# A change to a kernel

A Trainium2 kernel in Tile. Each change is traced through the code before it is run; then its result is given, and at the end why.

## The inputs

From the reference program:

~~~python
D_MODEL = 1024
BATCH = 1
SEQ = 512
DEPTH = 2
D_PLE = 256
D_LRU = 3 * D_MODEL // 4
D_RET = 3 * D_MODEL // 4
D_SGU = D_MODEL // 2
D_MIX = D_LRU + D_RET + D_SGU
LRU_BLOCKS = 8
LRU_BLOCK_DIM = D_LRU // LRU_BLOCKS
CONV_WIDTH = 4
LRU_C = 8.0
RET_HEADS = 6
RET_HEAD_DIM = D_RET // RET_HEADS
RET_CHUNK = 128
ROPE_BASE = 10000.0
SGU_GROUPS = 4
SGU_GROUP_DIM = D_SGU // SGU_GROUPS
SGU_CHUNK = 128
D_IN = 2 * D_LRU + 4 * D_RET + 3 * D_SGU
EPS = 1e-6
kernel_name = "hymba_lru_retention_sgu_trunk"
_first_inputs = setup_inputs
_narrow_inputs = setup_inputs
~~~

The reference program's inputs, by name, type and shape:

~~~text
x: float32 [1, 512, 1024]
p: float32 [2, 1, 512, 256]
positions: int32 [1, 512]
mix_norm: float32 [2, 1024]
w_in: float32 [2, 1024, 6144]
lru_conv_w: float32 [2, 4, 768]
lru_conv_b: float32 [2, 768]
lru_w_a: float32 [2, 8, 96, 96]
lru_b_a: float32 [2, 768]
lru_w_x: float32 [2, 8, 96, 96]
lru_b_x: float32 [2, 768]
lru_lambda: float32 [2, 768]
ret_norm: float32 [2, 768]
sgu_ln_g: float32 [2, 512]
sgu_ln_b: float32 [2, 512]
sgu_w_s: float32 [2, 4, 128, 128]
sgu_b_s: float32 [2, 4, 128]
w_out: float32 [2, 2048, 1024]
ple_norm: float32 [2, 1024]
w_ple_gate: float32 [2, 1024, 1024]
w_ple_proj: float32 [2, 256, 1024]
final_norm: float32 [1024]
~~~

## The kernel

This version passes the check below.

~~~python
from collections import deque
from contextlib import ExitStack
import numpy as np
import concourse.bass as bass
import concourse.tile as tile
from concourse import mybir
from concourse._compat import with_exitstack
F32 = mybir.dt.float32
F32R = mybir.dt.float32r
I32 = mybir.dt.int32
AF = mybir.ActivationFunctionType
ALU = mybir.AluOpType
P = 128
DM, S, DEPTH = 1024, 512, 2
KD = DM // P
NH, DH = 6, 128
D_LRU, D_RET, D_SGU = 768, 768, 512
RET_DECAY = 1.0 - 2.0 ** (-5.0 - np.arange(6))
CHUNK_DECAY = [float(x) for x in RET_DECAY**128]
OFF = {"xl": 0, "gl": 768, "q": 1536, "k": 2304, "v": 3072, "gr": 3840, "u": 4608, "vs": 5120, "gs": 5632}
EPS = 1e-6
LB, NB = 96, 8
LRU_GROUPS = [(0, 1), (2, 3), (4, 5), (6, 7)]
FAST = (("W11", "x11", "X"), ("W21", "x12", "Z"), ("Ta", "u1", "Y"), ("Tc", "v2", "X"), ("Tb", "v3", "X"), ("W22", "u4", "Y"), ("Td", "x22", "X"))
FIRST = ("W11", "W21", "Ta")
RSQRT_MAGIC = 1597463007.0
ROUND = 12582912.0
V_MIX, V_PLE, V_FIN, V_CW, V_CB, V_BA, V_BX, V_LAM, V_RN = 0, 16, 32, 40, 88, 100, 116, 132, 148
V_LG, V_LB, NVEC = 160, 168, 176
LOOK = 4
WARM = 11
def plan():
    out = []
    for l in range(DEPTH):
        out += [(l, "in", OFF["xl"] + P * f, 1024) for f in range(6)]
        out += [(l, "fast", (name, c), 1024) for name, _, _ in FAST for c in range(2)]
        lg = [(l, "lg", g, 2 * LB * len(LRU_GROUPS[g])) for g in range(4)]
        for c in range(4):
            if c % 2 == 1:
                out += [lg[c // 2]]
            out += [(l, "in", OFF["u"] + P * c, 1024), (l, "in", OFF["gs"] + P * c, 1024)]
        out += [(l, "osg", 0, 1024), (l, "osg", 1, 1024), lg[2], (l, "osg", 2, 1024), (l, "osg", 3, 1024), lg[3]]
        for h in range(NH):
            if h == 4:
                out += [(l, "inv", (OFF["v"] + P * h, kh), 1024) for kh in range(2)]
            out += [(l, "in", OFF[n] + P * h, 1024) for n in ("k", "q", "gr")]
        out += [(l, "in", OFF["gl"] + P * f, 1024) for f in range(6)]
        for f in range(0, 8, 2):
            out += [(l, "oret", f, 768), (l, "oret", f + 1, 768), (l, "olru", f, 768), (l, "olru", f + 1, 768)]
        out += [(l, "p", 0, 1024)]
        for f in range(8):
            out += [(l, "gate", P * f, 1024)]
            if f % 4 == 0:
                out += [(l, "pp", f // 4, 1024)]
    return out
def blocks_of(chunk):
    l, kind, idx, n = chunk
    if kind != "fast":
        return [chunk]
    return [(l, "quad", (q, idx[1]), n) for q in {"Ta": ("W12",), "Tc": ("W22",), "Tb": ("W12", "W22"), "Td": ("W21",)}.get(idx[0], idx[:1])]
def stored():
    return list(dict.fromkeys(b for chunk in plan() for b in blocks_of(chunk)))
def rows(chunk):
    return LB if chunk[1] == "lg" else P
SLOTS = [
    {"y": range(0, 16), "uy": range(16, 32), "v": range(36, 40), "vs": range(32, 36), "xc": range(16, 20), "sgu": range(22, 30), "v45": (30, 31),
     "ret": list(range(22, 30)) + list(range(32, 36)), "lru": list(range(36, 40)) + list(range(16, 22)) + [30, 31], "p": range(32, 36)},
    {"y": range(16, 32), "uy": range(0, 16), "v": range(36, 40), "vs": range(32, 36), "xc": range(0, 4), "sgu": range(6, 14), "v45": (14, 15),
     "ret": list(range(6, 14)) + list(range(32, 36)), "lru": list(range(36, 40)) + list(range(0, 6)) + [14, 15], "p": range(0, 4)},
    {"y": range(0, 0)},
]
@with_exitstack
def trunk(ctx, tc, a):
    nc = tc.nc
    cp = ctx.enter_context(tc.tile_pool(name="cp", bufs=1))
    wp = ctx.enter_context(tc.tile_pool(name="wp", bufs=4))
    tp = ctx.enter_context(tc.tile_pool(name="tp", bufs=2))
    ps = ctx.enter_context(tc.tile_pool(name="ps", bufs=4, space=bass.MemoryType.PSUM))
    V, SC, G, T = nc.vector, nc.scalar, nc.gpsimd, nc.tensor
    def f32(t):
        return t.bitcast(F32)
    def slot_tiles(slots, name):
        return [cp.tile([P, S], F32, tag=f"a{s}", name=f"{name}{i}") for i, s in enumerate(slots)]
    def act_tiles(slots, name):
        t = [cp.tile([P, S], F32R, tag=f"a{s}", name=f"{name}{i}") for i, s in enumerate(slots)]
        return list(zip(t[0::2], t[1::2]))
    chunks = plan()
    at, offs = 0, {}
    for b in stored():
        offs[b] = at
        at += rows(b) * b[3]
    st = {"raw": 0, "cv": 0, "use": 0}
    raws, ready, sums = {}, {}, {}
    def halves(i, n):
        return [slice(0, n // 2), slice(n // 2, n)] if i < 2 else [slice(0, n)]
    def source(b):
        return a["wall"][offs[b] : offs[b] + rows(b) * b[3]].rearrange("(p c) -> p c", p=rows(b))
    def after(i):
        l, kind, idx, n = chunks[i]
        before = {"Ta": "W11", "Tc": "Ta", "Td": "Tc"}.get(idx[0]) if kind == "fast" else None
        return chunks.index((l, kind, (before, idx[1]), n)) if before else -1
    def emit_raw():
        i = st["raw"]
        l, kind, idx, n = chunks[i]
        m = rows(chunks[i])
        running = kind == "fast" and idx[0] in ("W11", "Ta", "Tc", "Td")
        if after(i) >= 0:
            r = sums[idx[1]]
        elif running:
            r = sums[idx[1]] = wp.tile([P, 1024], F32, tag="rawq", name=f"rawq{i}", bufs=2)
        else:
            r = wp.tile([P, 1024], F32, tag="raw", name=f"raw{i}")
        for k, b in enumerate(blocks_of(chunks[i])):
            if k or after(i) >= 0:
                G.dma_start(out=r, in_=source(b), accum_op=ALU.add)
            else:
                for c in halves(i, n):
                    nc.sync.dma_start(out=r[:m, c], in_=source(b)[:, c])
        raws[i] = r
        st["raw"] += 1
    def emit_cv():
        i = st["cv"]
        l, kind, idx, n = chunks[i]
        r = raws.pop(i)
        if kind == "p":
            x = act_tiles(SLOTS[l]["p"], f"p{l}_")
            for k in range(2):
                SC.copy(x[k][0], r[:, S * k : S * k + S])
                V.tensor_sub(x[k][1], r[:, S * k : S * k + S], f32(x[k][0]))
            ready[i] = x
        else:
            hi = wp.tile([P, 1024], F32R, tag="whi", name=f"whi{i}")
            lo = wp.tile([P, 1024], F32R, tag="wlo", name=f"wlo{i}")
            m = rows(chunks[i])
            for c in halves(i, n):
                if i < 2:
                    V.tensor_copy(hi[:m, c], r[:m, c])
                else:
                    SC.copy(hi[:m, c], r[:m, c])
                if kind == "in" and idx < OFF["gl"] and i > 3:
                    SC.activation(lo[:m, c], r[:m, c], AF.Copy, scale=-1.0)
                    G.dma_start(out=lo[:m, c], in_=source(chunks[i])[:, c], accum_op=ALU.add)
                else:
                    V.tensor_sub(lo[:m, c], r[:m, c], f32(hi[:m, c]))
            ready[i] = (hi, lo)
        st["cv"] += 1
    def prefetch(upto):
        while st["cv"] < min(upto, len(chunks)):
            while st["raw"] < min(st["cv"] + 3, len(chunks)) and after(st["raw"]) < st["cv"]:
                emit_raw()
            emit_cv()
    def take(l, kind, idx):
        i = st["use"]
        assert chunks[i][:3] == (l, kind, idx), (chunks[i], l, kind, idx)
        prefetch(i + 1)
        st["use"] += 1
        return ready.pop(i)
    bg = deque()
    side = []
    def step(pe, evict=None, look=LOOK, n_bg=3, pre=None):
        prefetch(st["use"] + look)
        pe()
        for e in side:
            e[0] -= 1
        while side and side[0][0] <= 0:
            side.pop(0)[1]()
        for _ in range(min(n_bg, len(bg))):
            bg.popleft()()
        if pre:
            pre()
        if evict:
            evict()
    def drain():
        while bg:
            bg.popleft()()
    def mm3(out, wh, wl, xh, xl, first, last, more=False):
        T.matmul(out, wh, xh, start=first, stop=False, skip_group_check=more)
        T.matmul(out, wh, xl, start=False, stop=False, skip_group_check=more)
        T.matmul(out, wl, xh, start=False, stop=last, skip_group_check=more)
    def bank(tag="mm", bufs=4, shape=(P, S), name="acc"):
        return ps.tile(list(shape), F32, tag=tag, name=name, bufs=bufs)
    cst = cp.tile([P, 4], F32, name="cst")
    V.memset(cst[:, 0:1], float(np.float32(np.pi / 2)))
    V.memset(cst[:, 1:2], 1e-34)
    SC.activation(cst[:, 2:3], cst[:, 0:1], AF.Square)
    vec = cp.tile([P, NVEC], F32, name="vec")
    nc.scalar.dma_start(out=vec, in_=a["vecs"])
    hT = cp.tile([P, KD, S], F32, name="hT")
    for d in range(KD):
        nc.sync.dma_start(out=hT[:, d, :], in_=a["xT"][:, d, :])
        if d < 2:
            emit_raw()
    spt = tp.tile([P, S], F32, tag="r0", name="spt")
    lam, *sp_tmp = [spt[:, 2 * NB * i : 2 * NB * i + 2 * NB] for i in range(5)]
    nc.sync.dma_start(out=lam, in_=a["vecs"][:, V_LAM : V_LAM + 2 * NB])
    ident = cp.tile([P, P], F32, name="ident")
    nc.sync.dma_start(out=ident, in_=a["ident"])
    inv = cp.tile([P, 2], F32, name="inv")
    nc.sync.dma_start(out=inv, in_=a["rope_c"])
    retc = cp.tile([P, 3 * NH], F32, name="retc")
    nc.sync.dma_start(out=retc, in_=a["ret_c"])
    cosT = cp.tile([P, S], F32, name="cosT")
    sinT = cp.tile([P, S], F32, name="sinT")
    posi = cosT.bitcast(I32)
    nc.sync.dma_start(out=posi, in_=a["positions"].partition_broadcast(P))
    ones = cp.tile([P, P], F32, name="ones")
    V.memset(ones, 1.0)
    mask = cp.tile([P, P], F32, name="mask")
    G.affine_select(mask, ones, pattern=[[1, P]], compare_op=ALU.is_ge, fill=0.0, base=0, channel_multiplier=-1)
    onesr = cp.tile([P, P], F32R, name="onesr")
    V.tensor_copy(onesr, ones)
    warm = bank("o", 1, name="warm")
    for _ in range(WARM):
        T.matmul(warm[:, :P], ones, ones, start=True, stop=True)
    def ret_c(i, h):
        return retc[:, NH * i + h : NH * i + h + 1]
    def col(base, i):
        return vec[:, base + i : base + i + 1]
    def rsqrt(v, n):
        y = tp.tile([P, n], F32, tag="rs_y", name="rs_y", bufs=4)
        t = tp.tile([P, n], F32, tag="rs_t", name="rs_t", bufs=4)
        V.tensor_scalar(y.bitcast(I32), v.bitcast(I32), -0.5, RSQRT_MAGIC, op0=ALU.mult, op1=ALU.add)
        for _ in range(3):
            V.tensor_mul(t, y, y)
            V.scalar_tensor_tensor(t, t, -0.5, v, op0=ALU.mult, op1=ALU.mult)
            V.scalar_tensor_tensor(y, t, 1.5, y, op0=ALU.add, op1=ALU.mult)
        return y
    nrm = {}
    def norm_tile(d, wbase, x):
        h = hT[:, d, :]
        if x is not None:
            SC.activation(x[d][0], h, AF.Copy, scale=col(wbase, d))
            V.scalar_tensor_tensor(x[d][1], h, col(wbase, d), f32(x[d][0]), op0=ALU.mult, op1=ALU.subtract)
        norm_square(d, slice(0, S))
    def norm_square(d, c):
        n = c.stop - c.start
        sq = tp.tile([P, S], F32, tag="sq", name=f"sq{d}")
        SC.activation(sq[:, :n], hT[:, d, c], AF.Square)
        if d == 0:
            nrm["acc"] = tp.tile([P, S], F32, tag="m2", name="nacc")
            nrm["sq0"] = sq
        elif d == 1:
            V.tensor_add(nrm["acc"], nrm["sq0"], sq)
        else:
            if n < S and d == KD - 1:
                nrm["last"] = sq
            else:
                (V if d == KD - 1 else G).tensor_add(nrm["acc"][:, c], nrm["acc"][:, c], sq[:, :n])
    def norm_stat(t0=0, nt=4, diag=True):
        v = tp.tile([P, nt], F32, tag="nv", name="nv")
        if diag:
            pst = bank("st", 1, (P, 4), name="nst")
            for t in range(nt):
                T.matmul(pst[:, t : t + 1], nrm["acc"][:, P * (t0 + t) : P * (t0 + t) + P], ones[:, 0:1], start=True, stop=True)
            V.tensor_scalar(v, pst, 1.0 / DM, EPS, op0=ALU.mult, op1=ALU.add)
        else:
            pst = [bank(tag, 1, (P, 1), name="nst" + tag) for tag in ("st", "o")]
            for t in range(nt):
                T.matmul(pst[t], nrm["acc"][:, P * (t0 + t) : P * (t0 + t) + P], ones[:, 0:1], start=True, stop=False)
            for t in range(nt):
                T.matmul(pst[t], nrm["last"][:, P * t : P * t + P], ones[:, 0:1], start=False, stop=True)
            for t in range(nt):
                V.tensor_scalar(v[:, t : t + 1], pst[t], 1.0 / DM, EPS, op0=ALU.mult, op1=ALU.add)
        r = rsqrt(v, nt)
        if not diag:
            return r
        rh = tp.tile([P, 4], F32R, tag="rh", name="rh")
        rl = tp.tile([P, 4], F32R, tag="rl", name="rl")
        V.tensor_copy(rh, r)
        V.tensor_sub(rl, r, f32(rh))
        nrm["dg"] = [tp.tile([P, S], F32R, tag=t, name="n" + t, bufs=b) for t, b in (("sgm", 1), ("sq", 2))]
        for x, dg in zip((rh, rl), nrm["dg"]):
            for t in range(4):
                V.tensor_scalar(dg[:, P * t : P * t + P], ident, f32(x)[:, t : t + 1], None, op0=ALU.mult)
        nrm["r"] = r
    def norm_bcast():
        R = bank("st", 1, name="nR")
        T.matmul(R, onesr, nrm["dg"][0], start=True, stop=False)
        T.matmul(R, onesr, nrm["dg"][1], start=False, stop=True)
        nrm["R"] = tp.tile([P, S], F32, tag="R", name="R", bufs=1)
        SC.copy(nrm["R"], R)
        rn = tp.tile([P, 8], F32, tag="rn", name="rn")
        V.tensor_copy(rn[:, 0:4], nrm["r"])
        V.tensor_mul(rn[:, 4:8], nrm["r"], nrm["r"])
        nrm["rn"] = rn
    def feat_steps(l, y, kinds, evicts, look=LOOK, n_bg=3, mid=None):
        accs = []
        def pe():
            ws = [take(l, *k) for k in kinds]
            for _ in kinds:
                accs.append(bank())
            for k in range(KD):
                for acc, (wh, wl) in zip(accs, ws):
                    mm3(acc, wh[:, P * k : P * k + P], wl[:, P * k : P * k + P], *y[k], k == 0, k == KD - 1)
            if mid:
                mid()
        step(pe, lambda: [e(acc) for e, acc in zip(evicts, accs)], look=look, n_bg=n_bg)
    def tok_steps(l, y, off, evict):
        ws = []
        for th in range(2):
            accs = []
            def pe():
                if not ws:
                    ws.extend([take(l, "inv", (off, 0)), take(l, "inv", (off, 1))])
                acc = bank(shape=(P, 2, 256))
                accs.append(acc)
                for j in range(2):
                    t = slice(P * (2 * th + j), P * (2 * th + j) + P)
                    for k in range(KD):
                        wh, wl = ws[k // 4]
                        c = slice(256 * (k % 4), 256 * (k % 4) + 256)
                        mm3(acc[:, j, :], y[k][0][:, t], y[k][1][:, t], wh[:, c], wl[:, c], k == 0, k == KD - 1)
            step(pe, lambda: evict(th, accs[0]), look=LOOK if th == 0 else LOOK - 2)
    def split_to(x, src, e=None):
        SC.copy(x[0], src)
        (e or V).tensor_sub(x[1], src, f32(x[0]))
    def silu_scaled(acc, name):
        x = tp.tile([P, S], F32, tag="sg", name=f"sx{name}", bufs=3)
        V.tensor_mul(x, acc, nrm["R"])
        SC.activation(x, x, AF.Silu)
        return x
    def parts(x, bits, n):
        out = []
        for _ in range(n):
            if x == 0.0:
                break
            e = np.floor(np.log2(x))
            q = 2.0 ** (e - bits + 1)
            h = np.floor(x / q) * q
            out.append(float(h))
            x -= h
        return out
    def rope_tables():
        ang = tp.tile([P, S], F32, tag="m2", name="ang")
        n1 = tp.tile([P, S], F32, tag="r0", name="n1")
        n2 = tp.tile([P, S], F32, tag="r1", name="n2")
        big = 2 * np.pi * 2.0**14
        c1 = parts(big, 9, 5)
        c2 = parts(2 * np.pi, 9, 5)
        tmp = tp.tile([P, S], F32, tag="m2", name="angt")
        p2 = float(np.float32(2 * np.pi))
        def red(n, c, out=ang, x=ang):
            return lambda: V.scalar_tensor_tensor(out, n, -c, x, op0=ALU.mult, op1=ALU.add)
        def first():
            V.tensor_copy(ang, posi)
            V.tensor_scalar(ang, ang, inv[:, 0:1], None, op0=ALU.mult)
        def rnd(n, m, x=ang):
            def f():
                V.tensor_scalar(n, x, float(1.0 / m), ROUND, op0=ALU.mult, op1=ALU.add)
                V.tensor_scalar(n, n, -ROUND, None, op0=ALU.add)
            return f
        def last():
            V.tensor_scalar(ang, ang, float(np.float32(3.1415925)), -float(np.float32(3.1415925)), op0=ALU.min, op1=ALU.max)
            SC.activation(sinT, ang, AF.Sin, scale=inv[:, 1:2])
            SC.activation(n1, ang, AF.Abs)
            SC.activation(cosT, n1, AF.Sin, scale=-1.0, bias=cst[:, 0:1])
        ops = [first, rnd(n1, big), red(n1, c1[0]), red(n1, c1[1])]
        ops += [red(n1, c1[2], out=tmp), red(n1, c1[3], out=tmp, x=tmp), rnd(n2, 2 * np.pi, x=tmp), red(n2, c2[0])]
        ops += [red(n1, c1[2]), red(n2, c2[1]), red(n1, c1[3]), red(n2, c2[2]), red(n1, c1[4]), red(n2, c2[3]), red(n2, c2[4])]
        ops += [rnd(n1, 2 * np.pi), red(n1, p2), red(n1, 2 * np.pi - p2), last]
        return ops
    sp4 = cp.tile([P, 2 * NB], F32, name="sp4")
    spm8 = cp.tile([P, 2 * NB], F32, name="spm8")
    def softplus():
        e, d, s, q = sp_tmp
        V.tensor_scalar(d, lam, -1.0, None, op0=ALU.mult)
        V.tensor_tensor(e, lam, d, op=ALU.max)
        SC.activation(e, e, AF.Exp, scale=-1.0)
        V.tensor_scalar(s, e, 2.0, None, op0=ALU.add)
        V.reciprocal(s, s)
        V.tensor_mul(s, s, e)
        V.tensor_mul(q, s, s)
        V.tensor_scalar(e, q, 1.0 / 17, 1.0 / 15, op0=ALU.mult, op1=ALU.add)
        for k in (13, 11, 9, 7, 5, 3, 1):
            V.tensor_mul(e, e, q)
            V.tensor_scalar(e, e, 1.0 / k, None, op0=ALU.add)
        V.tensor_mul(e, e, s)
        V.tensor_scalar(d, d, 0.0, None, op0=ALU.max)
        V.scalar_tensor_tensor(d, e, 2.0, d, op0=ALU.mult, op1=ALU.add)
        V.tensor_scalar(sp4, d, 4.0, None, op0=ALU.mult)
        V.tensor_scalar(spm8, d, -8.0, None, op0=ALU.mult)
    y = act_tiles(SLOTS[0]["y"], "y0_")
    norm_tile(0, V_MIX, y)
    prefetch(1)
    for d in range(1, KD):
        norm_tile(d, V_MIX, y)
    def norm_finish():
        norm_stat()
        norm_bcast()
    for l in range(DEPTH):
        U = cp.tile([LB, NB, S], F32, tag="U", name="U")
        xc = {}
        def lru_split(g):
            def f():
                for b, x in zip(LRU_GROUPS[g], act_tiles(SLOTS[l]["xc"], f"xc{l}{g}_")):
                    SC.copy(x[0][:LB], U[:, b, :])
                    V.tensor_sub(x[1][:LB], U[:, b, :], f32(x[0])[:LB])
                    xc[b] = x
            return f
        uy = act_tiles(SLOTS[l]["uy"], f"uy{l}_")
        def fast_sums(j):
            z = [tp.tile([P, S], F32, tag="sq", name=f"fz{j}{i}") for i in range(2)]
            e = [tp.tile([P, 2, 256], F32, tag="m2", name=f"fe{j}{i}") for i in range(2)]
            def sums():
                for i in range(2):
                    SC.activation(z[i], hT[:, 2 * j + i, :], AF.Copy, scale=col(V_MIX + 8 * l, 2 * j + i))
                n1, n2 = slice(0, 256), slice(256, 512)
                V.tensor_sub(e[0][:, 0, :], z[0][:, n2], z[1][:, n2])
                V.tensor_sub(e[0][:, 1, :], e[0][:, 0, :], z[0][:, n1])
                V.tensor_sub(e[1][:, 0, :], z[0][:, n1], z[0][:, n2])
                V.tensor_add(e[1][:, 1, :], z[1][:, n1], e[0][:, 1, :])
            def split():
                for i in range(2):
                    split_to(uy[2 * j + i], e[i].rearrange("p a b -> p (a b)"))
            return [sums, split]
        def fast_operand(name, k, t):
            if name[0] == "x":
                x, c = y[2 * k + int(name[2]) - 1], 256 * (int(name[1]) - 1)
            else:
                i = ("u1", "v2", "v3", "u4").index(name)
                x, c = uy[2 * k + i // 2], 256 * (i % 2)
            c = slice(c + P * t, c + P * t + P)
            return x[0][:, c], x[1][:, c]
        def blocks(c):
            at = P * c
            while at < P * c + P:
                b, r = divmod(at, LB)
                n = min(LB - r, P * c + P - at)
                yield b, r, at - P * c, n
                at += n
        def conv(c):
            def f(acc):
                u = tp.tile([P, S], F32, tag="r1", name=f"xcv{c}")
                xs = tp.tile([P, S], F32, tag="sg", name=f"xs{c}", bufs=3)
                V.tensor_mul(xs, acc, nrm["R"])
                SC.activation(u, xs, AF.Identity, scale=col(V_CW, l * 24 + 18 + c), bias=col(V_CB, l * 6 + c))
                for j in range(1, 4):
                    V.scalar_tensor_tensor(u[:, j:], xs[:, : S - j], col(V_CW, l * 24 + 6 * (3 - j) + c), u[:, j:], op0=ALU.mult, op1=ALU.add)
                for b, r, r0, n in blocks(c):
                    nc.scalar.dma_start(out=U[r : r + n, b, :], in_=u[r0 : r0 + n, :])
            return f
        feat_steps(l, y, [("in", 0), ("in", P)], [conv(0), conv(1)], mid=norm_finish)
        bg.extend([f for j in range(4) for f in fast_sums(j)])
        for c in range(2, 6):
            feat_steps(l, y, [("in", P * c)], [conv(c)])
            if l == 0 and c == 2:
                softplus()
        rn = nrm["rn"]
        bs = cp.tile([P, 512], F32, tag="qk", name="bs")
        ws = cp.tile([P, 4, P], F32, tag="qq", name="ws")
        bt = cp.tile([P, 512], F32, tag="qt", name="bt")
        nc.sync.dma_start(out=bs, in_=a["sgu_b_s"][l].partition_broadcast(P))
        nc.sync.dma_start(out=ws, in_=a["wsT"][l])
        G.affine_select(ws, ws, pattern=[[0, 4], [1, P]], compare_op=ALU.is_ge, fill=0.0, base=0, channel_multiplier=-1)
        vs = slot_tiles(SLOTS[l]["vs"], f"vs{l}_")
        v4 = slot_tiles(SLOTS[l]["v"], f"v{l}_")
        bst = tp.tile([P, 4, 2, 6], F32, tag="bst", name="bst", bufs=1)
        mv = tp.tile([P, 4, 2], F32, tag="mv", name="mv", bufs=1)
        def ln_stats(t):
            for c in range(2):
                V.bn_stats(bst[:, t, c, :], vs[t][:, 256 * c : 256 * c + 256])
        banks = {}
        def fast_step(name, xn, at):
            first = name in FIRST
            def pe():
                ws = [take(l, "fast", (name, c)) for c in range(2)]
                if first:
                    banks[at] = [bank() for _ in range(2)]
                for t in range(2):
                    for k in range(4):
                        wh, wl = ws[k // 2]
                        c = slice(512 * (k % 2), 512 * (k % 2) + 512)
                        xh, xl = fast_operand(xn, k, t)
                        mm3(banks[at][t], xh, xl, wh[:, c], wl[:, c], first and k == 0, k == 3, more=not first)
            def ev():
                for t in range(2):
                    acc = banks[at][t]
                    if name == "W11":
                        SC.copy(v4[t], acc)
                    elif name == "W21":
                        V.tensor_add(v4[t], acc, v4[t])
                    elif name == "Tc":
                        SC.copy(vs[t], acc)
                    elif name == "Tb":
                        SC.copy(vs[2 + t], acc)
                        V.tensor_sub(vs[2 + t], banks["Y"][t], vs[2 + t])
                        ln_stats(2 + t)
                    elif name == "W22":
                        V.tensor_sub(vs[t], acc, vs[t])
                        ln_stats(t)
                    elif name == "Td":
                        SC.copy(v4[2 + t], acc)
            step(pe, ev, n_bg=3)
        def ln_apply():
            for t in range(4):
                V.bn_aggr(mv[:, t, :], bst[:, t, :, :])
            vv = tp.tile([P, 4], F32, tag="nv", name="lnv")
            V.tensor_mul(vv, mv[:, :, 1], rn[:, 4:8])
            V.tensor_scalar(vv, vv, EPS, None, op0=ALU.add)
            r = rsqrt(vv, 4)
            V.tensor_mul(r, r, rn[:, 0:4])
            for t in range(4):
                V.tensor_scalar(vs[t], vs[t], mv[:, t, 0:1], r[:, t : t + 1], op0=ALU.subtract, op1=ALU.mult)
        def bias_rows():
            rs = bank("o", 1, name="rs")
            T.matmul(rs, ones, ws.rearrange("p a b -> p (a b)"), start=True, stop=True)
            for c in range(4):
                g = slice(P * c, P * c + P)
                V.scalar_tensor_tensor(bt[:, g], rs[:, g], col(V_LB, 4 * l + c), bs[:, g], op0=ALU.mult, op1=ALU.add)
        def lru_group(g):
            rts, Ts, sTs, wsg = {}, {}, {}, []
            grp = LRU_GROUPS[g]
            def gate_step(gate, b):
                accs = []
                def pe():
                    if not wsg:
                        wsg.extend(take(l, "lg", g))
                    acc = (bank("sc", 2) if gate else bank())[:LB]
                    accs.append(acc)
                    c = LB * (gate * len(grp) + b - grp[0])
                    mm3(acc, wsg[0][:LB, c : c + LB], wsg[1][:LB, c : c + LB], xc[b][0][:LB], xc[b][1][:LB], True, True)
                def ev():
                    t = tp.tile([P, S], F32, tag=f"r{gate}", name=f"rg{gate}{b}")[:LB]
                    SC.activation(t, accs[0], AF.Sigmoid, bias=col(V_BA if gate == 0 else V_BX, l * NB + b)[:LB])
                    if gate == 0:
                        rts[b] = t
                    else:
                        V.tensor_mul(U[:, b, :], U[:, b, :], t)
                step(pe, ev, look=LOOK if (gate == 0 and b == grp[0]) else LOOK - 1, n_bg=1)
            for b in grp:
                for gate in range(2):
                    gate_step(gate, b)
            def tanh_exp():
                for b in grp:
                    Ts[b] = tp.tile([P, S], F32, tag="r1", name=f"lT{b}")[:LB]
                    SC.activation(Ts[b], rts[b], AF.Tanh, scale=sp4[:LB, l * NB + b : l * NB + b + 1])
                for b in grp:
                    SC.activation(rts[b], rts[b], AF.Exp, scale=spm8[:LB, l * NB + b : l * NB + b + 1])
            def sqrts():
                for b in grp:
                    sTs[b] = tp.tile([P, S], F32, tag="sq", name=f"sT{b}")[:LB]
                    SC.activation(sTs[b], Ts[b], AF.Sqrt, bias=cst[:LB, 1:2])
            def recur(b):
                def f():
                    u, A = U[:, b, :], rts[b]
                    V.scalar_tensor_tensor(A, A, 1.0, Ts[b], op0=ALU.add, op1=ALU.mult)
                    V.tensor_scalar(A, A, -1.0, 1.0, op0=ALU.mult, op1=ALU.add)
                    V.scalar_tensor_tensor(Ts[b], A, 1.0, sTs[b], op0=ALU.add, op1=ALU.mult)
                    V.tensor_mul(u, u, Ts[b])
                    V.tensor_tensor_scan(u, A, u, 0.0, op0=ALU.mult, op1=ALU.add)
                return f
            bg.extend([tanh_exp, sqrts] + [recur(b) for b in grp])
        drain()
        if l == 0:
            bg.extend(rope_tables())
        for product in FAST[:-1]:
            fast_step(*product)
        bg.extend([ln_apply, bias_rows])
        fast_step(*FAST[-1])
        drain()
        sm = act_tiles(SLOTS[l]["sgu"], f"sm{l}_")
        for c in range(4):
            hold = {}
            def mix():
                mx = bank("o", 1, (P, 4, P), name="mx")
                for n in range(4):
                    T.matmul(mx[:, n, :], vs[n][:, P * c : P * c + P], ws[:, c, :], start=True, stop=True)
                m1 = tp.tile([P, 4, P], F32, tag="m2", name=f"m1_{c}")
                b = bt[:, P * c : P * c + P].unsqueeze(1).to_broadcast([P, 4, P])
                V.scalar_tensor_tensor(m1, mx, col(V_LG, 4 * l + c), b, op0=ALU.mult, op1=ALU.add)
                m1 = m1.rearrange("p a b -> p (a b)")
                V.tensor_mul(m1, m1, nrm["R"])
                hold["m1"] = m1
            def u_ev(acc):
                hold["m2"] = tp.tile([P, S], F32, tag="m2", name=f"m2_{c}")
                V.tensor_mul(hold["m2"], hold["m1"], acc)
            def g_ev(acc):
                sg = silu_scaled(acc, f"s{c}")
                m2 = hold["m2"]
                def fin(c=c):
                    V.tensor_mul(m2, m2, sg)
                    split_to(sm[c], m2)
                bg.append(fin)
            if c % 2 == 1:
                drain()
                lru_group(c // 2)
            feat_steps(l, y, [("in", OFF["u"] + P * c)], [u_ev], mid=mix)
            if c % 2 == 0:
                bg.append(lru_split(c // 2))
            feat_steps(l, y, [("in", OFF["gs"] + P * c)], [g_ev])
        def sgu_out():
            for f in range(4):
                accs = []
                if f == 1:
                    bg.append(lru_split(2))
                elif f == 2:
                    drain()
                    lru_group(2)
                elif f == 3:
                    bg.append(lru_split(3))
                def pe():
                    wh, wl = take(l, "osg", f)
                    for j in range(2):
                        acc = bank()
                        accs.append(acc)
                        for k in range(4):
                            c = slice(256 * k + P * j, 256 * k + P * j + P)
                            mm3(acc, wh[:, c], wl[:, c], *sm[k], k == 0, k == 3)
                def ev():
                    for j in range(2):
                        d = 2 * f + j
                        V.tensor_add(hT[:, d, :], hT[:, d, :], accs[j])
                step(pe, ev)
        drain()
        sgu_out()
        drain()
        lru_group(3)
        rm = act_tiles(SLOTS[l]["ret"], f"rm{l}_")
        def values(h, n):
            if h < 4:
                return v4[n][:, P * h : P * h + P]
            return v45[n // 2].rearrange("p (a b) -> p a b", a=2)[:, n % 2, P * (h % 2) : P * (h % 2) + P]
        for h in range(NH):
            if h == 4:
                v45 = slot_tiles(SLOTS[l]["v45"], f"v45{l}_")
                tok_steps(l, y, OFF["v"] + P * h, lambda th, acc: SC.copy(v45[th].rearrange("p (a b) -> p a b", a=2), acc))
            hd = {}
            def rope_ev(nm):
                def f(acc):
                    t = cp.tile([P, S], F32, tag="qt", name=f"rt{nm}{h}")
                    o = cp.tile([P, S], F32, tag="q" + nm, name=f"{nm}{h}")
                    V.tensor_mul(t[0:64, :], acc[64:128, :], sinT[64:128, :])
                    V.tensor_mul(t[64:128, :], acc[0:64, :], sinT[0:64, :])
                    V.tensor_mul(o, acc, cosT)
                    V.tensor_add(o, o, t)
                    hd[nm] = o
                return f
            def g_ev(acc):
                hd["sg"] = silu_scaled(acc, f"r{h}")
            feat_steps(l, y, [("in", OFF["k"] + P * h)], [rope_ev("k")])
            feat_steps(l, y, [("in", OFF["q"] + P * h)], [rope_ev("q")])
            def scores(h=h, hd=hd):
                k, q = hd["k"], hd["q"]
                kf = tp.tile([P, 8], F32, tag="kf", name=f"kf{h}")
                V.tensor_scalar(kf[:, 0:4], rn[:, 4:8], ret_c(0, h), None, op0=ALU.mult)
                V.tensor_scalar(kf[:, 4:8], rn[:, 4:8], ret_c(1, h), None, op0=ALU.mult)
                b = bank("sc", 2, (P, 4, P), name="sc")
                t = bank("sc", 2, (P, 4, P), name="kt")
                s = tp.tile([P, 4, P], F32, tag="r1", name=f"s{h}")
                kn = tp.tile([P, 4, P], F32, tag="r0", name=f"kn{h}")
                for n in range(3):
                    T.transpose(t[:, n, :], k[:, P * n : P * n + P], ident)
                for n in range(4):
                    c = slice(P * n, P * n + P)
                    T.matmul(b[:, n, :], k[:, c], q[:, c], start=True, stop=True)
                for n in range(3):
                    SC.activation(kn[:, n, :], t[:, n, :], AF.Copy, scale=kf[:, 4 + n : 5 + n])
                for n in range(4):
                    V.scalar_tensor_tensor(s[:, n, :], b[:, n, :], kf[:, n : n + 1], mask, op0=ALU.mult, op1=ALU.mult)
                hd["s"], hd["kn"] = s, kn
            def states(h=h, hd=hd):
                kv = bank("st", 1, (P, 4, P), name="kv")
                st_ = tp.tile([P, 4, P], F32, tag="r1", name=f"st{h}")
                for n in range(3):
                    T.matmul(kv[:, n, :], hd["kn"][:, n, :], values(h, n), start=True, stop=True)
                for n in range(3):
                    if n == 0:
                        V.tensor_copy(st_[:, 0, :], kv[:, 0, :])
                    else:
                        V.scalar_tensor_tensor(st_[:, n, :], st_[:, n - 1, :], CHUNK_DECAY[h], kv[:, n, :], op0=ALU.mult, op1=ALU.add)
                hd["st"] = st_
            def omm(h=h, hd=hd):
                o = bank("o", 1, name="o")
                for n in range(4):
                    c = slice(P * n, P * n + P)
                    T.matmul(o[:, c], hd["s"][:, n, :], values(h, n), start=True, stop=n == 0)
                    if n:
                        T.matmul(o[:, c], hd["q"][:, c], hd["st"][:, n - 1, :], start=False, stop=True)
                of = tp.tile([P, 8], F32, tag="of", name=f"of{h}")
                V.tensor_scalar(of[:, 0:4], rn[:, 0:4], ret_c(2, h), None, op0=ALU.mult)
                V.tensor_mul(of[:, 4:8], of[:, 0:4], of[:, 0:4])
                oq = cp.tile([P, 4, P], F32, tag="qt", name="oq")
                SC.activation(oq.rearrange("p a b -> p (a b)"), o, AF.Square)
                v = tp.tile([P, 4], F32, tag="nv", name="ov")
                V.reduce_sum(v, oq, axis=mybir.AxisListType.X)
                V.scalar_tensor_tensor(v, v, 1.0 / DH, of[:, 4:8], op0=ALU.mult, op1=ALU.mult)
                V.tensor_scalar(v, v, EPS, None, op0=ALU.add)
                r = rsqrt(v, 4)
                V.tensor_mul(r, r, of[:, 0:4])
                ob = tp.tile([P, S], F32, tag="sq", name="ob")
                for t in range(4):
                    SC.activation(ob[:, P * t : P * t + P], o[:, P * t : P * t + P], AF.Copy, scale=r[:, t : t + 1])
                hd["ob"] = ob
            def otr(h=h, hd=hd):
                oT = bank("o", 1, name="oT")
                for t in range(4):
                    c = slice(P * t, P * t + P)
                    T.transpose(oT[:, c], hd["ob"][:, c], ident)
                m = tp.tile([P, S], F32, tag="m2", name=f"rm{h}")
                V.scalar_tensor_tensor(m, oT, col(V_RN, l * 6 + h), hd["sg"], op0=ALU.mult, op1=ALU.mult)
                split_to(rm[h], m)
            feat_steps(l, y, [("in", OFF["gr"] + P * h)], [g_ev])
            side.extend([[1, scores], [2, states], [3, omm], [5, otr]])
            side.sort(key=lambda e: e[0])
        ml = act_tiles(SLOTS[l]["lru"], f"ml{l}_")
        for c in range(6):
            hc = tp.tile([P, S], F32, tag="r0", name=f"hc{c}")
            for b, r, r0, n in blocks(c):
                nc.scalar.dma_start(out=hc[r0 : r0 + n, :], in_=U[r : r + n, b, :])
            def gl_ev(acc):
                sg = silu_scaled(acc, f"l{c}")
                V.tensor_mul(hc, hc, sg)
                split_to(ml[c], hc)
            feat_steps(l, y, [("in", OFF["gl"] + P * c)], [gl_ev])
        z = act_tiles(SLOTS[l]["y"], f"z{l}_")
        for f in range(0, 8, 2):
            accs = {}
            for kind, x, first in (("oret", rm, True), ("olru", ml, False)):
                for j in range(2):
                    def pe():
                        wh, wl = take(l, kind, f + j)
                        if first:
                            accs[j] = bank()
                        for k in range(6):
                            c = slice(P * k, P * k + P)
                            mm3(accs[j], wh[:, c], wl[:, c], *x[k], first and k == 0, not first and k == 5)
                    def ev():
                        if not first:
                            d = f + j
                            V.tensor_add(hT[:, d, :], hT[:, d, :], accs[j])
                            norm_tile(d, V_PLE + 8 * l, z)
                    step(pe, ev)
        last = l == DEPTH - 1
        y = None if last else act_tiles(SLOTS[l + 1]["y"], f"y{l + 1}_")
        x = take(l, "p", 0)
        wpp = None
        tails = [(f, slice(0, S)) for f in range(KD)]
        if last:
            tails = tails[:6] + [(f, slice(256 * c, 256 * c + 256)) for c in range(2) for f in (6, 7)]
        wg, fins = {}, []
        for f, tk in tails:
            n = tk.stop - tk.start
            accs = []
            def pe(f=f, tk=tk, n=n, accs=accs):
                nonlocal wpp
                if f not in wg:
                    wg[f] = take(l, "gate", P * f)
                if f % 4 == 0:
                    wpp = take(l, "pp", f // 4)
                acc, b = bank(), bank("sc", 2, name=f"pp{f}")
                accs.extend([acc[:, :n], b[:, :n]])
                wh, wl = wg[f]
                for k in range(KD):
                    c = slice(P * k, P * k + P)
                    mm3(acc[:, :n], wh[:, c], wl[:, c], z[k][0][:, tk], z[k][1][:, tk], k == 0, k == KD - 1)
                for k in range(2):
                    c = slice(S * k + P * (f % 4), S * k + P * (f % 4) + P)
                    mm3(b[:, :n], wpp[0][:, c], wpp[1][:, c], x[k][0][:, tk], x[k][1][:, tk], k == 0, k == 1)
                if f == 1:
                    norm_finish()
            def ev(f=f, tk=tk, n=n, accs=accs):
                g = tp.tile([P, S], F32, tag="sg", name=f"pg_{f}", bufs=3)[:, :n]
                h = hT[:, f, tk]
                V.tensor_mul(g, accs[0], nrm["R"][:, tk])
                SC.activation(g, g, AF.Sigmoid)
                V.tensor_mul(g, g, accs[1])
                V.tensor_add(h, h, g)
                if last:
                    norm_square(f, tk)
                    SC.activation(h, h, AF.Copy, scale=col(V_FIN, f))
                else:
                    norm_tile(f, V_MIX + 8 * (l + 1), y)
            if f == 0:
                first_ev = ev
            step(pe, None if f == 0 else ev, pre=first_ev if f == 1 else None)
            if last and f == KD - 1:
                fins.append((tk.start // P, norm_stat(tk.start // P, 2, False)))
    for t0, r in fins:
        for t in range(2):
            tok = slice(P * (t0 + t), P * (t0 + t) + P)
            for half in range(2):
                acc = bank()
                for d in range(4):
                    T.transpose(acc[:, P * d : P * d + P], hT[:, 4 * half + d, tok], ident)
                o = cp.tile([P, S], F32, tag=f"a{32 + 2 * (t0 + t) + half}", name=f"o{t0}{t}{half}")
                if half == 0 or t0 == 0:
                    SC.activation(o, acc, AF.Copy, scale=r[:, t : t + 1])
                else:
                    V.tensor_scalar(o, acc, r[:, t : t + 1], None, op0=ALU.mult)
                nc.sync.dma_start(out=a["out"][tok, S * half : S * half + S], in_=o)
def layout(inp):
    f = np.float32
    w_in, w_out = inp["w_in"], inp["w_out"]
    p = np.ascontiguousarray(inp["p"][:, 0].transpose(0, 2, 1)).reshape(DEPTH, 2, P, S)
    def kt(w, r0, n, f0, nf):
        return w[r0 : r0 + n * P, f0 : f0 + nf].reshape(n, P, nf).transpose(1, 0, 2)
    arrs = []
    for l, kind, idx, n in stored():
        if kind == "quad":
            k, f0 = int(idx[0][1]) - 1, OFF[("v", "vs")[int(idx[0][2]) - 1]]
            x = np.stack([w_in[l][P * j : P * j + P, f0 : f0 + 512] for j in (4 * idx[1] + k, 4 * idx[1] + 2 + k)], 1)
        elif kind == "p":
            x = p[l].transpose(1, 0, 2)
        elif kind == "pp":
            x = kt(inp["w_ple_proj"][l], 0, 2, 512 * idx, 512)
        elif kind == "in":
            x = kt(w_in[l], 0, 8, idx, P)
        elif kind == "inv":
            x = kt(w_in[l], 512 * idx[1], 4, idx[0], 256)
        elif kind == "lg":
            b = LRU_GROUPS[idx]
            x = np.concatenate([inp[w][l, b[0] : b[-1] + 1].transpose(1, 0, 2).reshape(LB, -1) for w in ("lru_w_a", "lru_w_x")], 1)
        elif kind == "osg":
            x = kt(w_out[l], 1536, 4, 256 * idx, 256)
        elif kind == "oret":
            x = kt(w_out[l], 768, 6, P * idx, P)
        elif kind == "olru":
            x = kt(w_out[l], 0, 6, P * idx, P)
        else:
            x = kt(inp["w_ple_gate"][l], 0, 8, idx, P)
        assert x.size == rows((l, kind)) * n
        arrs.append(x.reshape(-1))
    def cols(v):
        return v.reshape(-1, P).T
    def cols96(v):
        return np.concatenate([v.reshape(-1, LB).T, np.zeros((P - LB, v.size // LB), f)])
    vecs = np.concatenate([(cols96 if k in ("lru_b_a", "lru_b_x", "lru_lambda") else cols)(inp[k]) for k in ("mix_norm", "ple_norm", "final_norm", "lru_conv_w", "lru_conv_b", "lru_b_a", "lru_b_x", "lru_lambda", "ret_norm", "sgu_ln_g", "sgu_ln_b")], 1)
    assert vecs.shape == (P, NVEC)
    half = DH // 2
    invf = (10000.0 ** (-np.arange(half) / half)).astype(f)
    sgn = np.concatenate([np.ones(half, f), -np.ones(half, f)])
    g, at = RET_DECAY[None, :], np.arange(P)[:, None]
    ret_c = np.concatenate([g ** -(at + 1.0) * DH**-0.5, g ** (P - 1.0 - at) * DH**-0.5, g ** (at + 1.0)], 1)
    return {
        "wall": np.concatenate(arrs),
        "xT": np.ascontiguousarray(inp["x"][0].T.reshape(KD, P, S).transpose(1, 0, 2)),
        "vecs": np.ascontiguousarray(vecs),
        "positions": np.ascontiguousarray(inp["positions"][0]),
        "rope_c": np.stack([np.concatenate([invf, invf]), sgn], 1),
        "ident": np.eye(P, dtype=f),
        "ret_c": ret_c.astype(f),
        "sgu_b_s": np.ascontiguousarray(inp["sgu_b_s"].reshape(DEPTH, 512)),
        "wsT": np.ascontiguousarray(inp["sgu_w_s"].transpose(0, 3, 1, 2)),
    }
def kernel(**inputs):
    import concourse.bacc as _bacc
    from concourse.bass_utils import run_bass_kernel_spmd as _run
    nc = _bacc.Bacc("TRN2", target_bir_lowering=False, num_devices=1)
    arrays = layout({k: np.asarray(v) for k, v in inputs.items()})
    aps = {n: nc.dram_tensor(f"in_{n}", x.shape, mybir.dt.from_np(x.dtype), kind="ExternalInput").ap() for n, x in arrays.items()}
    aps["out"] = nc.dram_tensor("out_dram", (S, DM), F32, kind="ExternalOutput").ap()
    with tile.TileContext(nc) as tc:
        trunk(tc, aps)
    r = _run(nc, [{f"in_{n}": x for n, x in arrays.items()}], core_ids=[0])
    return r.results[0]["out_dram"].reshape(1, S, DM)
~~~

## The check

Each version is built for the chip and then run in the instruction-level simulator with its race detector on. The run must end, and the outputs must be finite and agree with the reference within bounds. A version can fail by a data race, a semaphore race, a deadlock, NaN or inf, wrong values, a read of memory that it has not written, or a refusal by the build. The simulator fills memory that was never written with NaN and refuses most reads of bytes that still belong to an earlier tile. Tile gives a tile its slot at its first write; tiles of one tag take their slots in the order in which the code first writes them, while other ready work may be reordered; a deadlock over slots is found when the kernel is built.

## Change 1, to the kernel above

~~~diff
--- before.py
+++ after.py
@@ -21,7 +21,7 @@
 EPS = 1e-6
 LB, NB = 96, 8
 LRU_GROUPS = [(0, 1), (2, 3), (4, 5), (6, 7)]
-FAST = (("W11", "x11", "X"), ("W21", "x12", "Z"), ("Ta", "u1", "Y"), ("Tc", "v2", "X"), ("Tb", "v3", "X"), ("W22", "u4", "Y"), ("Td", "x22", "X"))
+FAST = (("W11", "x11", "X"), ("W21", "x12", "Z"), ("Ta", "u1", "Y"), ("Tc", "v2", "X"), ("Tb", "v3", "X"), ("Td", "x22", "X"), ("W22", "u4", "Y"))
 FIRST = ("W11", "W21", "Ta")
 RSQRT_MAGIC = 1597463007.0
 ROUND = 12582912.0
@@ -156,8 +156,9 @@
         st["use"] += 1
         return ready.pop(i)
     bg = deque()
+    lazy = deque()
     side = []
-    def step(pe, evict=None, look=LOOK, n_bg=3, pre=None):
+    def step(pe, evict=None, look=LOOK, n_bg=3, pre=None, n_lazy=1):
         prefetch(st["use"] + look)
         pe()
         for e in side:
@@ -166,6 +167,8 @@
             side.pop(0)[1]()
         for _ in range(min(n_bg, len(bg))):
             bg.popleft()()
+        for _ in range(min(n_lazy, len(lazy))):
+            lazy.popleft()()
         if pre:
             pre()
         if evict:
@@ -283,7 +286,7 @@
         V.tensor_copy(rn[:, 0:4], nrm["r"])
         V.tensor_mul(rn[:, 4:8], nrm["r"], nrm["r"])
         nrm["rn"] = rn
-    def feat_steps(l, y, kinds, evicts, look=LOOK, n_bg=3, mid=None):
+    def feat_steps(l, y, kinds, evicts, look=LOOK, n_bg=3, mid=None, n_lazy=1):
         accs = []
         def pe():
             ws = [take(l, *k) for k in kinds]
@@ -294,7 +297,7 @@
                     mm3(acc, wh[:, P * k : P * k + P], wl[:, P * k : P * k + P], *y[k], k == 0, k == KD - 1)
             if mid:
                 mid()
-        step(pe, lambda: [e(acc) for e, acc in zip(evicts, accs)], look=look, n_bg=n_bg)
+        step(pe, lambda: [e(acc) for e, acc in zip(evicts, accs)], look=look, n_bg=n_bg, n_lazy=n_lazy)
     def tok_steps(l, y, off, evict):
         ws = []
         for th in range(2):
@@ -331,13 +334,10 @@
             x -= h
         return out
     def rope_tables():
-        ang = tp.tile([P, S], F32, tag="m2", name="ang")
-        n1 = tp.tile([P, S], F32, tag="r0", name="n1")
-        n2 = tp.tile([P, S], F32, tag="r1", name="n2")
+        ang, n1, n2, tmp = slot_tiles((20, 21, 30, 31), "rope")
         big = 2 * np.pi * 2.0**14
         c1 = parts(big, 9, 5)
         c2 = parts(2 * np.pi, 9, 5)
-        tmp = tp.tile([P, S], F32, tag="m2", name="angt")
         p2 = float(np.float32(2 * np.pi))
         def red(n, c, out=ang, x=ang):
             return lambda: V.scalar_tensor_tensor(out, n, -c, x, op0=ALU.mult, op1=ALU.add)
@@ -428,21 +428,24 @@
                 n = min(LB - r, P * c + P - at)
                 yield b, r, at - P * c, n
                 at += n
+        xs_at = slot_tiles([*SLOTS[l]["vs"], *SLOTS[l]["v"][2:]], f"xs{l}_")
         def conv(c):
-            def f(acc):
+            xs = xs_at[c]
+            def taps():
                 u = tp.tile([P, S], F32, tag="r1", name=f"xcv{c}")
-                xs = tp.tile([P, S], F32, tag="sg", name=f"xs{c}", bufs=3)
-                V.tensor_mul(xs, acc, nrm["R"])
                 SC.activation(u, xs, AF.Identity, scale=col(V_CW, l * 24 + 18 + c), bias=col(V_CB, l * 6 + c))
                 for j in range(1, 4):
                     V.scalar_tensor_tensor(u[:, j:], xs[:, : S - j], col(V_CW, l * 24 + 6 * (3 - j) + c), u[:, j:], op0=ALU.mult, op1=ALU.add)
                 for b, r, r0, n in blocks(c):
                     nc.scalar.dma_start(out=U[r : r + n, b, :], in_=u[r0 : r0 + n, :])
+            def f(acc):
+                V.tensor_mul(xs, acc, nrm["R"])
+                lazy.append(taps)
             return f
         feat_steps(l, y, [("in", 0), ("in", P)], [conv(0), conv(1)], mid=norm_finish)
         bg.extend([f for j in range(4) for f in fast_sums(j)])
         for c in range(2, 6):
-            feat_steps(l, y, [("in", P * c)], [conv(c)])
+            feat_steps(l, y, [("in", P * c)], [conv(c)], n_lazy=0)
             if l == 0 and c == 2:
                 softplus()
         rn = nrm["rn"]
@@ -465,7 +468,7 @@
             def pe():
                 ws = [take(l, "fast", (name, c)) for c in range(2)]
                 if first:
-                    banks[at] = [bank() for _ in range(2)]
+                    banks[at] = [bank("sc", 2) if at == "Z" else bank() for _ in range(2)]
                 for t in range(2):
                     for k in range(4):
                         wh, wl = ws[k // 2]
@@ -490,7 +493,7 @@
                         ln_stats(t)
                     elif name == "Td":
                         SC.copy(v4[2 + t], acc)
-            step(pe, ev, n_bg=3)
+            step(pe, ev)
         def ln_apply():
             for t in range(4):
                 V.bn_aggr(mv[:, t, :], bst[:, t, :, :])
@@ -551,13 +554,13 @@
                 return f
             bg.extend([tanh_exp, sqrts] + [recur(b) for b in grp])
         drain()
-        if l == 0:
-            bg.extend(rope_tables())
         for product in FAST[:-1]:
             fast_step(*product)
         bg.extend([ln_apply, bias_rows])
         fast_step(*FAST[-1])
         drain()
+        if l == 0:
+            lazy.extend(rope_tables())
         sm = act_tiles(SLOTS[l]["sgu"], f"sm{l}_")
         for c in range(4):
             hold = {}
@@ -615,6 +618,8 @@
         sgu_out()
         drain()
         lru_group(3)
+        while lazy:
+            lazy.popleft()()
         rm = act_tiles(SLOTS[l]["ret"], f"rm{l}_")
         def values(h, n):
             if h < 4:
~~~

### Trace

1. The hunks, in order.
   - `FAST` swaps its last two entries, giving W11, W21, Ta, Tc, Tb, Td, W22. This alters `plan()`, `stored()` and the final `fast_step`.
   - `lazy` is a second deque. `step` and `feat_steps` gain `n_lazy=1`, popped after `bg` and before `pre` and `evict`.
   - `rope_tables` takes its four scratch tiles from tags a20, a21, a30, a31 instead of m2, r0, r1.
   - `conv` writes `xs` to `xs_at`: a32 to a35, a38, a39. Its taps move to `lazy`.
   - The steps for c = 2..5 use `n_lazy=0`.
   - Product Z takes its two banks from PSUM tag "sc".
   - `step(pe, ev)` drops an explicit 3 that equals the default.
   - The rope ops go to `lazy` after the second `drain()`, and are flushed after `lru_group(3)`.

2. Weights under the new order. Per layer the fast chunks sit at relative positions W11 0,1; W21 2,3; Ta 4,5; Tc 6,7; Tb 8,9; Td 10,11; W22 12,13. Does the running sum survive? The chain in `after` is W11, Ta, Tc, Td, and all four keep their relative order. For Td at 10, `after` gives 6. It is emitted only when `st["raw"] < st["cv"] + 3`, so cv is at least 8, and Tc at 6 is already converted. W22 and Tb each use fresh "raw" tiles. `offs` and `layout` both walk `stored()`, so the DRAM offsets agree. The `take` order follows `FAST` as well. This closes.

3. PSUM groups. X receives W11, Tc, Tb, Td, and Y receives Ta, W22. Tb's eviction reads `banks["Y"][t]` after Ta only, as its formula needs, and W22 still comes later. Td adds to X regardless of W22, so `v4[2 + t]` gets the same sum. The first matmul in each bank has `start=True` at k == 0. X and Y hold four "mm" banks and Z holds two "sc" banks, and no further "mm" or "sc" slot is asked for while they are open. The bank changes close.

4. Are all the `xs` readers traced before their slots pass on? The first feat step ends with taps0 and taps1 appended. The four next steps pop none and append taps2 to taps5. The fast steps then pop one each:
   - W11 pops taps0, W21 taps1, Ta taps2.
   - Tc pops taps3, then its eviction writes `vs[0]`, `vs[1]` (a32, a33), whose readers taps0 and taps1 are past.
   - Tb pops taps4, then its eviction writes `vs[2]`, `vs[3]` (a34, a35), after taps2 and taps3.
   - Td pops taps5, then writes `v4[2]`, `v4[3]` (a38, a39), after taps4 and taps5.

   The slots are handed on in traced order. U is complete before `lru_split(0)`. In layer 1, a32 to a35 last held `p` and a38, a39 last held `ml`, both fully read before the layer begins.

5. Rope scratch. The tags a20, a21, a30, a31 last held parts of `uy`, whose final readers are the fast products. `lazy.extend(rope_tables())` comes after W22 and `drain()`, so the first rope write follows them. The next users are `v45` on a30, a31 at h == 4 and `ml` on a20, a21. The loop `while lazy: lazy.popleft()()` stands before the head loop, so `cosT` and `sinT` exist before `rope_ev`. No slot cycle appears.

6. The swap also changes which product runs in the last `fast_step`. Before it stands `bg.extend([ln_apply, bias_rows])`. Inside `step` the order is `pe()`, side work, `bg.popleft()()` up to three times, the lazy pop, then `evict()`. Is everything `ln_apply` reads written by then?
   - `bg` is emptied by the `drain()` before the loop, and the rope ops no longer fill it. The six steps of `FAST[:-1]` pop nothing from it.
   - It then holds exactly `ln_apply` and `bias_rows`, and `n_bg=3` pops both right after W22's matmuls, before W22's `ev`.
   - `ln_apply` runs `V.bn_aggr(mv[:, t, :], bst[:, t, :, :])` for t = 0..3.

7. The writers of `bst` are only the `ln_stats` calls. Tb's `ev` calls `ln_stats(2 + t)`, which fills t = 2 and 3. W22's `ev` calls `ln_stats(t)`, which fills t = 0 and 1, and that `ev` has not been called yet. In layer 0 the tile `bst` is [P, 4, 2, 6] under its own tag with one slot, with no earlier writer under that tag. So `bn_aggr` for t = 0 reads 12 floats per partition that nothing has written. Can scheduling rescue it? The later `bn_stats` is recorded after the read, so dependency tracking makes it a write-after-read. The write must wait for the read, and no permitted reordering puts it first.

8. Consequences. The bytes are NaN from the simulator's fill, so `mv[:, 0, :]`, column 0 of `vv`, and `r` are not usable. `V.tensor_scalar(vs[t], vs[t], mv[:, t, 0:1], ...)` then spoils `vs[0]` and `vs[1]`, which hold only Tc's X. After that W22's `ev` computes `acc - vs[t]` from the spoiled tile, and nothing applies the layer norm again. Even with finite bytes the values would be wrong. In layer 1 the new `bst` tile has the same partial fill, over the slot's old content.

9. Remaining places. `bias_rows` reads `ws`, `bs` and the vectors, all written earlier, and its "o" bank is free. `softplus` at c == 2 uses `spt` under r0, untouched by the taps, which take r1. The new operands are ordinary fp32 SBUF tiles on the same engines as before, with PSUM read only by vector and scalar ops. No build refusal or race is seen.

10. Weighing. The one certain fault is the layer-0 `bn_aggr` on `bst[:, 0]` and `bst[:, 1]` before any `bn_stats` wrote them. It holds on every schedule. The forecast is a failure that is first met as a read of never-written memory, with NaN as the nearest other description.

Verdict before the run: it reads memory that it has not written, or goes out of bounds (chance of passing: 2 in 100).

### Result

The version read memory that it had not written, or went out of bounds.

~~~text
RuntimeError: Attempt to read data for sbuf tensor bst_551 (id: 132) accessed memory that's uninitialized
~~~

## Trying a fix

Steps 6 and 7 found this fault: the message's `bst_551` is the layer norm's `bst`, which `ln_apply` reads during product W22, before that product's `ev` calls `ln_stats(t)`. A repair must trace `ln_apply` after that eviction, for both layers.

~~~diff
--- before.py
+++ after.py
@@ -557,6 +557,7 @@
         for product in FAST[:-1]:
             fast_step(*product)
-        bg.extend([ln_apply, bias_rows])
+        bg.append(bias_rows)
         fast_step(*FAST[-1])
+        bg.append(ln_apply)
         drain()
         if l == 0:
~~~

All four `ln_stats` calls now precede `bn_aggr`, and `drain()` applies the norm before `mix` reads `vs`. The product order, `lazy` taps and rope scratch stay. `bias_rows` needs nothing from W22, and no tile, bank or slot is added. The remaining risk is a fault hidden behind the first one, in the reused slots or the "sc" banks; recounting their readers shows none. Chance of passing: 91 in 100.

The patched version passed the check.

The run confirms that the order of `ln_apply` was the fault that stopped this version; it does not test the tap, rope or "sc" edits one by one, and the patched version was not run on a chip. The patch cures the fault and keeps the change. It gives up only tracing `ln_apply` inside the last product's step, between its matmuls and its eviction. The code shows no other place to mend.

## Why change 1 failed

The rule is that a consumer must be traced after its producer. It comes from the code, and the check's statement on unwritten memory turns the breach into a refused read.

Before the change, the last product was Td, whose `ev` touches no statistics. W22's `ev` ran inside the `FAST[:-1]` loop, so the work queued after that loop was safe. A chip would be harmed too (not run): stale statistics would be used, and W22's `ev` would then subtract already normalised data.

The trace in hindsight. The forecast was right, and steps 6 and 7 decided it.

Step 1 is wrong that the swap alters `stored()`. All four quad blocks first appear in W11, W21, Ta and Tc, which keep their order, so `dict.fromkeys` gives the same list and the DRAM layout is unchanged; only `plan()` and the last two `fast_step` calls change. Step 2's conclusion on the offsets still holds.

Another slip is in step 8: "column 0 of `vv`, and `r` are not usable". Columns 0 and 1 of both are spoiled, while columns 2 and 3 come from Tb's `ln_stats(2 + t)` and are written.

The failing run did not settle the closures of steps 2 to 5 on weights, banks, `xs` and rope scratch. The patched version keeps those edits and passed with both layers run, which supports them together in the simulator, though no run tested one alone.

To carry over. When a list of steps is reordered and its last entry is treated specially, check what that entry's eviction writes against any deferred work queued before it, because here `step` pops `bg` before it calls `evict`.
